# A change to a kernel

A Trainium2 kernel in raw Bass. Each change is traced through the code before it is run; then its result is given, and at the end why.

## The inputs

From the reference program:

~~~python
D_MODEL = 1024
BATCH = 1
SEQ = 256
DEPTH = 1
EPS = 1e-5
ROPE_THETA = 10000.0
GLA_HEADS = 4
GLA_DK = 64
GLA_DV = 128
GLA_GATE_RANK = 16
GLA_GATE_TEMP = 16.0
GLA_CHUNK = 64
GLA_QK = GLA_HEADS * GLA_DK
GLA_V = GLA_HEADS * GLA_DV
DIL_PAIRS = ((128, 1), (512, 4), (2048, 16))
DIL_GROUPS = 3
DIL_HEADS = 4
DIL_HEAD_DIM = 128
DIL_BLOCK = 128
DIL_W = DIL_GROUPS * DIL_HEADS * DIL_HEAD_DIM
DIL_OUT = DIL_HEADS * DIL_HEAD_DIM
N_BRANCHES = 2
MEM_LEN = 256
XATTN_HEADS = 4
XATTN_HEAD_DIM = 128
N_EXPERTS = 32
TOP_K = 4
D_FF = D_MODEL
SWIGLU_ALPHA = 1.702
SWIGLU_LIMIT = 7.0
MOE_BLOCK = 256
IN_SIZES = (GLA_QK, GLA_QK, GLA_V, GLA_V, GLA_GATE_RANK, DIL_W, DIL_W, DIL_W)
D_IN = 2 * GLA_QK + 2 * GLA_V + GLA_GATE_RANK + 3 * DIL_W
kernel_name = "hybrid_gla_dilated_moe_block"
~~~

The reference program's inputs, by name, type and shape:

~~~text
x: float32 [1, 256, 1024]
mem: float32 [1, 256, 1024]
positions: int32 [1, 256]
norm1_g: float32 [1, 1024]
w_in: float32 [1, 1024, 6160]
w_gla_a2: float32 [1, 16, 256]
b_gla_a2: float32 [1, 256]
gla_norm_g: float32 [1, 512]
w_branch_gla: float32 [1, 512, 1024]
w_branch_dil: float32 [1, 512, 1024]
w_branch_gate: float32 [1, 1024, 2048]
b_branch_gate: float32 [1, 2048]
w_mix_out: float32 [1, 1024, 1024]
norm2_g: float32 [1, 1024]
mem_norm_g: float32 [1, 1024]
w_xq: float32 [1, 1024, 512]
w_xkv: float32 [1, 1024, 1024]
w_xo: float32 [1, 512, 1024]
norm3_g: float32 [1, 1024]
w_router: float32 [1, 1024, 32]
b_router: float32 [1, 32]
w_gate: float32 [1, 32, 1024, 1024]
b_gate: float32 [1, 32, 1024]
w_up: float32 [1, 32, 1024, 1024]
b_up: float32 [1, 32, 1024]
w_down: float32 [1, 32, 1024, 1024]
b_down: float32 [1, 32, 1024]
final_norm_g: float32 [1024]
~~~

## The kernel

This version passes the check below. Parts that the changes do not touch are left out, as marked.

~~~python
from contextlib import ExitStack
import numpy as np
import concourse.bass as bass
from concourse import mybir
F32 = mybir.dt.float32
F16 = mybir.dt.float16
I32 = mybir.dt.int32
U32 = mybir.dt.uint32
ALU = mybir.AluOpType
ACT = mybir.ActivationFunctionType
AX = mybir.AxisListType.X
P = 128
T = 256
TT = T // P
D = 1024
C = D // P
M = 256
EPS = 1e-5
# ... lines 19 to 25 left out
E = 32
TOPK = 4
SLOTS = 64
EG = 4
GROUPS = E // EG
ROUNDS = T // SLOTS
LIMIT = 7.0
ALPHA = 1.702
# ... lines 34 to 42 left out
BANKS = 8
# ... lines 44 to 49 left out
FILLS = ["vec"] + [f"x_T{i}" for i in range(4)] + ["q_g", "k_g", "alr", "v_g0", "v_g1", "r_g0", "r_g1", "lg"]
# ... lines 51 to 55 left out
for _h in range(NH):
# ... lines 57 to 59 left out
    else:
        FILLS += [f"pt{_h - 1}{g}" for g in range(NG)]
    if _h == 2:
        FILLS += ["pv0"]
FILLS += ["xk0"] + [f"pt3{g}" for g in range(NG)] + ["pv1"]
for _i in range(2):
    FILLS += [f"bg{2 * _i}", f"bg{2 * _i + 1}", f"bd{2 * _i}", f"bd{2 * _i + 1}"]
# ... lines 67 to 73 stand in the diff
                  "xo0": "xo01", "xo1": "xo11"})
_N = FILLS.index("f_T0")
BANK = {f: i % BANKS if i < _N else (i - _N) % 4 for i, f in enumerate(FILLS)}
TURN = {f: sum(BANK[e] == BANK[f] for e in FILLS[:i]) for i, f in enumerate(FILLS)}
USES = [sum(BANK[f] == b for f in FILLS) for b in range(BANKS)]
def _program(nc, A, out):
    ctx = ExitStack()
    with ctx:
        def sb(name, shape, dt=F32):
            return ctx.enter_context(nc.sbuf_tensor(name, shape, dt))
        def sem(name):
            return ctx.enter_context(nc.semaphore(name))
# ... lines 86 to 88 left out
        reg_m = sb("reg_m", [P, C * T])
        reg_t = sb("reg_t", [P, C * T])
# ... lines 91 to 93 left out
        ident = sb("ident", [P, P])
        tri16 = sb("tri16", [P, P])
        tri_s = sb("tri_s", [P, P])
        ones = sb("ones", [P, P])
        masks = sb("masks", [P, 6, P])
        vT = sb("vT", [P, 44])
        iota_s = sb("iota_s", [P, SLOTS])
        iota_e = sb("iota_e", [P, E])
# ... lines 102 to 108 stand in the diff
        neg_half = sb("neg_half", [P, 4])
        over = sb("over", [P, 1], I32)
        place, gate, mask = route[:, 0], route[:, 1], route[:, 2]
        def region(r, at, *shape):
            n = int(np.prod(shape))
            v = r[:, at:at + n]
            if len(shape) == 1:
                return v
            names = "abcdef"[:len(shape)]
            return v.rearrange(f"p ({' '.join(names)}) -> p {' '.join(names)}",
                               **{k: s for k, s in zip(names[1:], shape[1:])})
# ... lines 120 to 124 left out
        brows = region(ring, at + 6144, 2, D)
        kS = region(ring, at + 9216, 2, TT, NSUB, P)
        S = region(ring, at + 11264, 2, 9 * P)
# ... lines 128 to 138 left out
        def parts(r, at, chunks):
            return r[:, at:at + chunks * T].bitcast(F16).rearrange("p (k c t) -> p k c t", k=2, c=chunks)
        def paired(u):
            return cut[u % EARLY].rearrange("p k (i c n) -> p k i c n", i=2, c=C)
        def rotary_cut(u, part, i):
            src = raw[u % EARLY].rearrange("p (c i n) -> p c i n", c=2 * C, i=2)
            dst = cut[u % EARLY].rearrange("p k (i c n) -> p k i c n", i=2, c=2 * C)
# ... lines 146 to 159 stand in the diff
        alr = region(reg_g, 2048, T)
        w2 = region(reg_g, 2304, T)
        w_alr = region(reg_g, 2560, C, 16)
        w_alr16 = reg_g[:, 3968:4096].bitcast(F16).rearrange("p (k c n) -> p k c n", k=2, c=C)
# ... lines 164 to 178 left out
        gateT = region(reg_o, 1024, T)
# ... lines 180 to 199 left out
        g4 = region(reg_l, 2096, TT, TOPK)
        logit = region(reg_l, 2112, TT, E)
        totals = region(reg_l, 2176, E)
        pt = [ctx.enter_context(nc.psum_tensor(f"bank{b}", [P, 512], F32)) for b in range(BANKS)]
        ld_x = [sem(f"ld_x{t}") for t in range(TT)]
        ld_mem, ld_rows, ld_small, ld_alr, ld_route, ld_late, ld_brows, consts = (sem(n) for n in
            ("ld_mem", "ld_rows", "ld_small", "ld_alr", "ld_route", "ld_late", "ld_brows", "consts"))
        half_ld = [sem(f"half_ld{s}") for s in range(EARLY)]
        w_high, w_low = sem("w_high"), sem("w_low")
        f_high, f_low = sem("f_high"), sem("f_low")
        x_high = sem("x_high")
        alr_cut = sem("alr_cut")
        late_ld = [sem(f"late_ld{s}") for s in range(NSLOT)]
        gu_used, dn_used = sem("gu_used"), sem("dn_used")
        full = [sem(f"full{b}") for b in range(BANKS)]
        free = [sem(f"free{b}") for b in range(BANKS)]
        dve_chain, act_chain, pool_chain = sem("dve_chain"), sem("act_chain"), sem("pool_chain")
        norm_ss, norm_xn = sem("norm_ss"), sem("norm_xn")
        trig_in, trig_out = sem("trig_in"), sem("trig_out")
        mod_ready, masks_ready = sem("mod_ready"), sem("masks_ready")
        th_r, ln_ready, anchors, gla_exp, gla_qk, go_ss = (sem(n) for n in
            ("th_r", "ln_ready", "anchors", "gla_exp", "gla_qk", "go_ss"))
        s_ready, s_exp, s_prob, merged_sum, merged_ready = (sem(n) for n in
            ("s_ready", "s_exp", "s_prob", "merged_sum", "merged_ready"))
        xs_max, xs_exp, xs_prob = sem("xs_max"), sem("xs_exp"), sem("xs_prob")
        top_ready, top_exp, gate_ready, over_ready = (sem(n) for n in
            ("top_ready", "top_exp", "gate_ready", "over_ready"))
        sel_ready, selG_ready, gathered, xg_act, xg_dve, selT_full, selT_act, selT_dve = (sem(n) for n in
            ("sel_ready", "selG_ready", "gathered", "xg_act", "xg_dve", "selT_full", "selT_act", "selT_dve"))
# ... lines 229 to 234 stand in the diff
        def take(eng, name):
            eng.wait_ge(full[BANK[name]], TURN[name] + 1)
            return pt[BANK[name]]
        def emptied(eng, name):
            eng.wait_ge(free[BANK[name]], TURN[name] + 1)
        def chain(eng, s):
            count = [0]
            def link(ins):
                count[0] += 1
                ins.then_inc(s, 1)
                eng.wait_ge(s, count[0])
            return link
        def bc(ap, n):
            return ap.unsqueeze(2).to_broadcast([ap.shape[0], ap.shape[1], n])
        def mid(ap, n):
            return ap.unsqueeze(1).to_broadcast([ap.shape[0], n, ap.shape[1]])
# ... lines 251 to 271 left out
        for q in range(8):
            SRC[f"eg{q}"] = w_gate_br[:, :, q * 256:(q + 1) * 256]
        def slot_of(v):
# ... lines 275 to 282 stand in the diff
            more = eng.value_load(over[0:1, 0:1], min_val=0, max_val=1)
            with eng.If(more > 0):
                with eng.Fori(1, ROUNDS) as r:
# ... lines 286 to 299 stand in the diff
                m, q = ORDER[v % UPE]
                s = slot_of(v)
                src = mats[m][bass.ds(e, 1), :, q * UNIT:(q + 1) * UNIT]
# ... lines 303 to 310 left out
            first = [0]
# ... lines 312 to 337 left out
            def body(n, k):
                for v in range(per):
                    slot_left(v, k * EG)
                    load(v, n * EG + v // UPE)
# ... lines 342 to 357 left out
        def _(pool):
            link = chain(pool, pool_chain)
            roots = [0]
            def root(a, b):
                roots[0] += 1
                pool.wait_ge(root_asked, roots[0])
                pool.tensor_tensor(st[:, a:b], st[:, a:b], neg_half[:, 0:b - a], ALU.pow).then_inc(root_done, 1)
            link(pool.memset(ident[:], 0.0))
            pool.affine_select(out=ident[:], in_=ident[:], compare_op=ALU.not_equal, fill=1.0, base=0,
                               pattern=[[-1, P]], channel_multiplier=1).then_inc(consts, 1)
            link(pool.memset(neg_half[:], -0.5))
            pool.dma_start(w2[0:16, :], A["w_gla_a2"][0]).then_inc(ld_small, 16)
            pool.dma_start(w2[16:17, :], A["b_gla_a2"]).then_inc(ld_small, 16)
            pool.dma_start(invf, A["inv_freq"]).then_inc(ld_small, 16)
            pool.dma_start(pos_i, A["positions"].to_broadcast([P, T])).then_inc(ld_small, 16)
# ... lines 373 to 375 left out
            pool.affine_select(out=tri16[:], in_=tri16[:], compare_op=ALU.is_ge, fill=0.0, base=0,
                               pattern=[[1, P]], channel_multiplier=-1).then_inc(consts, 1)
            link(pool.memset(tri_s[:], 1.0))
            pool.affine_select(out=tri_s[:], in_=tri_s[:], compare_op=ALU.is_gt, fill=0.0, base=0,
                               pattern=[[1, P]], channel_multiplier=-1).then_inc(consts, 1)
            pool.memset(ones[:], 1.0).then_inc(consts, 1)
            pool.memset(alr[0:32, :], 1.0).then_inc(consts, 1)
            pool.memset(kS, 0.0).then_inc(consts, 1)
            pool.iota(iota_s[:], pattern=[[1, SLOTS]], base=0, channel_multiplier=0,
                      allow_small_or_imprecise_dtypes=True).then_inc(consts, 1)
            pool.iota(iota_e[:], pattern=[[1, E]], base=0, channel_multiplier=0,
                      allow_small_or_imprecise_dtypes=True).then_inc(consts, 1)
            pool.iota(diff_i, pattern=[[1, P]], base=T, channel_multiplier=-1).then_inc(consts, 1)
# ... lines 389 to 397 stand in the diff
            pool.wait_ge(mod_ready, 1)
            for m in (1, 3, 5):
                pool.affine_select(out=masks[:, m, :], in_=masks[:, m, :], compare_op=ALU.is_ge, fill=NEG,
# ... lines 401 to 406 left out
            pool.dma_start(b_dn[0:E, :], A["b_down"][0]).then_inc(ld_late, 16)
# ... lines 408 to 414 left out
        def _(act):
            link = chain(act, act_chain)
            for name, at_row, n in (("norm1_g", 0, 8), ("mem_norm_g", 8, 8), ("norm2_g", 16, 8),
                                    ("gla_norm_g", 24, 4), ("b_branch_gate", 28, 16)):
                act.dma_start(rows[at_row:at_row + n, :],
                              A[name][0].rearrange("(c p) -> c p", p=P)).then_inc(ld_rows, 16)
            def copy(dst, src):
                return act.activation(dst, src, ACT.Copy)
            def unscaled(dst, src):
                return act.activation(dst, src, ACT.Copy, scale=1 / WS)
            def free_bank(name):
                return free[BANK[name]]
# ... lines 427 to 441 left out
            def high(dst, src, scale):
                act.activation(dst, src, ACT.Copy, scale=scale).then_inc(x_high, 1)
# ... lines 444 to 447 left out
            def squares(norm, src, junk, t, part, n):
                act.activation(junk[:, t, part * n:(part + 1) * n], src[:, t, part * n:(part + 1) * n], ACT.Square,
                               accum_out=ssq[:, norm, t, part:part + 1]).then_inc(norm_ss, 1)
# ... lines 451 to 458 left out
            act.activation(w_alr16[:, 0], w_alr, ACT.Copy, scale=WS).then_inc(alr_cut, 1)
# ... lines 460 to 463 left out
            for name, dst in (("q_g", qg), ("k_g", kg)):
# ... lines 465 to 468 left out
                unscaled(dst.rearrange("p a b -> p (a b)"), b[:]).then_inc(free_bank(name), 1)
            b = take(act, "alr")
            act.wait_ge(consts, 9)
            act.activation(alr[0:16, :], b[0:16, 0:T], ACT.Copy, scale=1 / WS).then_inc(free_bank("alr"), 1)
# ... lines 473 to 476 left out
            for a in range(2):
                cut_ahead(f"v_g{a}")
                b = take(act, f"v_g{a}")
                unscaled(vg[:, :, a * 256:(a + 1) * 256], two_tiles(b)).then_inc(free_bank(f"v_g{a}"), 1)
# ... lines 481 to 493 left out
            copy(B.rearrange("p a b -> p (a b)"), b[:]).then_inc(free_bank("cum"), 1)
# ... lines 495 to 512 left out
            for g in range(NG):
                for a in range(2):
# ... lines 515 to 517 left out
                    unscaled(vd[:, :, o:o + 256], two_tiles(b)).then_inc(free_bank(f"v_d{g}{a}"), 1)
# ... lines 519 to 521 left out
            for t in range(TT):
                b = take(act, f"go{t}")
                for hd in range(GH):
                    act.activation(og[:, t, hd * P:(hd + 1) * P], b[:, hd * P:(hd + 1) * P], ACT.Square,
                                   accum_out=st[:, 8 + t * 4 + hd:9 + t * 4 + hd]).then_inc(go_ss, 1)
            def softmax_exp(hd):
                act.wait_ge(s_ready, hd + 1)
                for t, (c0, c1) in enumerate(((0, 3 * P), (3 * P, 9 * P))):
                    act.activation(S[:, hd % 2, c0:c1], S[:, hd % 2, c0:c1], ACT.Exp, scale=ATT_SCALE,
                                   bias=st[:, 36 + 2 * (hd % 2) + t:37 + 2 * (hd % 2) + t],
                                   accum_out=st[:, 40 + 2 * (hd % 2) + t:41 + 2 * (hd % 2) + t]).then_inc(s_exp, 1)
            def probs_T(hd):
                for g in range(2):
                    b = take(act, f"pt{hd}{g}")
                    copy(PT[:, hd % 2, g, :], b[:, 0:3 * P]).then_inc(free_bank(f"pt{hd}{g}"), 1)
            def branch_gates(q):
# ... lines 538 to 543 left out
                ins.then_inc(free_bank(f"eg{q}"), 1)
# ... lines 545 to 558 left out
            def x_keys(a):
                cut_ahead(f"xk{a}")
                b = take(act, f"xk{a}")
                unscaled(xk[:, 2 * a:2 * a + 2, :].rearrange("p a b -> p (a b)"), b[:])\
                    .then_inc(free_bank(f"xk{a}"), 1)
# ... lines 564 to 580 left out
            unscaled(xv[:, :, 0:256], two_tiles(b)).then_inc(free_bank("xv0"), 1)
# ... lines 582 to 584 left out
            def x_values(t):
                b = take(act, f"xv1{t}")
                unscaled(xv[:, t, 256:512], b[:, 0:256]).then_inc(free_bank(f"xv1{t}"), 1)
            def x_queries(a):
                b = take(act, f"xq{a}")
                unscaled(xq[:, 2 * a:2 * a + 2, :].rearrange("p a b -> p (a b)"), b[:])\
                    .then_inc(free_bank(f"xq{a}"), 1)
# ... lines 592 to 596 left out
            def x_exp(hd):
                act.wait_ge(xs_max, hd + 1)
                b = pt[BANK[f"xs{hd}"]]
                for t in range(TT):
                    act.activation(xP[:, hd, t, :], b[:, t * M:(t + 1) * M], ACT.Exp, scale=ATT_SCALE,
                                   bias=st[:, 44 + 2 * (hd % 2) + t:45 + 2 * (hd % 2) + t],
                                   accum_out=st[:, 48 + 2 * (hd % 2) + t:49 + 2 * (hd % 2) + t])\
                        .then_inc(xs_exp if t == 0 else free_bank(f"xs{hd}"), 1)
            def x_probs_T(hd):
                b = take(act, f"xt{hd}")
                copy(xPT[:, hd].rearrange("p a b -> p (a b)"), b[:]).then_inc(free_bank(f"xt{hd}"), 1)
# ... lines 608 to 614 left out
            x_probs_T(1)
            x_exp(3)
            x_probs_T(2)
# ... lines 618 to 645 stand in the diff
                        c = 2 * q + i
                        ins = act.activation(xg[:, c, :], pt[2][:, i * T:(i + 1) * T], ACT.Copy,
# ... lines 648 to 655 stand in the diff
                    for i in range(2):
                        act.wait_ge(g_ready, k * 2 * EG + (2 * j + i + 1))
                        act.activation(sg_sb[:, 4 * i:4 * i + 4, :], g_sb[:, 4 * i:4 * i + 4, :], ACT.Sigmoid,
                                       scale=ALPHA).then_inc(sg_ready, 1)
                    act.wait_ge(y_full, k * EG + (j + 1))
                    copy(y, pt[2][:]).then_inc(y_ready, 1)
            expert_groups(act, body)
            for t in range(TT):
                for i in range(2):
                    act.wait_ge(acc_full, 2 * t + i + 1)
                    act.activation(out_sb[:, t, i * 512:(i + 1) * 512], pt[4 + 2 * t + i][:], ACT.Square,
                                   accum_out=st[:, 56 + 2 * t + i:57 + 2 * t + i]).then_inc(fin_ss, 1)
        LINKS = 3 * 2 * EG
        def next_round(dve, r):
            dve.wait_ge(round_chain, r)
            dve.tensor_scalar(place, place, -float(SLOTS), None, ALU.add).then_inc(round_chain, 1)
# ... lines 672 to 674 left out
        def _(dve):
            link = chain(dve, dve_chain)
            roots = [0]
            def rsqrt_mean(dst, src, n):
                dve.tensor_scalar(dst, src, 1.0 / n, EPS, ALU.mult, ALU.add).then_inc(root_asked, 1)
                roots[0] += 1
                dve.wait_ge(root_done, roots[0])
            def free_bank(name):
                return free[BANK[name]]
            squared, halves, highs = [0], [0], [0]
# ... lines 685 to 702 left out
            def low_T(prefix, q, dst, gain):
# ... lines 704 to 709 left out
                ins.then_inc(free_bank(f"{prefix}{q}"), 1)
            def normed(norm, nparts, src, dst, at):
                squared[0] += TT * nparts
                dve.wait_ge(norm_ss, squared[0])
                if nparts == 1:
                    rsqrt_mean(st[:, at:at + 2], ssq[:, norm, :, 0], D)
                else:
                    link(dve.reduce_sum(st[:, at:at + 2], ssq[:, norm, :, 0:nparts], AX))
                    rsqrt_mean(st[:, at:at + 2], st[:, at:at + 2], D)
# ... lines 719 to 724 stand in the diff
            dve.tensor_scalar(vT[:, 24:28], b[:, 24:28], 0.5 / WS, None, ALU.mult)
            dve.tensor_scalar(vT[:, 28:44], b[:, 28:44], 0.5, None, ALU.mult).then_inc(free_bank("vec"), 1)
            emptied(dve, "vec")
# ... lines 728 to 751 left out
            dve.wait_ge(consts, 9)
# ... lines 753 to 762 left out
            for a in range(2):
# ... lines 764 to 767 left out
                dve.scalar_tensor_tensor(v, v, 1.0, b[:].rearrange("p (t n) -> p t n", t=TT), ALU.add, ALU.mult)\
                    .then_inc(free_bank(f"r_g{a}"), 1)
            b = take(dve, "lg")
            dve.wait_ge(ln_ready, 1)
            dve.scalar_tensor_tensor(la.rearrange("p a b -> p (a b)"), b[:], 0.0,
                                     lnz.rearrange("p a b -> p (a b)"), ALU.min, ALU.subtract)\
                .then_inc(free_bank("lg"), 1)
            def rotary(name, dst, before):
# ... lines 776 to 783 left out
                dve.tensor_tensor(dst[:, 1, :], rot[:, 0, 1, :], rot[:, 1, 0, :], ALU.add)\
                    .then_inc(free_bank(name), 1)
# ... lines 786 to 793 left out
            dve.tensor_copy(bT[:].rearrange("p a c e -> p (a c e)"), b[:]).then_inc(free_bank("bias"), 1)
# ... lines 795 to 818 left out
            for hd in range(GH):
# ... lines 820 to 823 left out
                dve.tensor_copy(scT[:, hd, 2 * P:3 * P], b[:, 2 * P:3 * P]).then_inc(free_bank(f"gs{hd}"), 1)
# ... lines 825 to 828 left out
            for t in range(TT):
# ... lines 830 to 836 left out
                ins.then_inc(free_bank(f"go{t}"), 1)
            maskf = masks[:].rearrange("p m s -> p (m s)")
            def scores(hd):
# ... lines 840 to 842 left out
                dve.tensor_tensor_reduce(out=S[:, i, 0:3 * P].rearrange("p (g s) -> p g s", g=NG),
                                         in0=b[:, 0:3 * P].rearrange("p (g s) -> p g s", g=NG),
                                         in1=masks[:, 1::2, :], scale=1.0, scalar=-3e38, op0=ALU.add, op1=ALU.max,
                                         accum_out=st[:, 32:33]).then_inc(free_bank(f"s{hd}0"), 1)
                b = take(dve, f"s{hd}1a")
                dve.tensor_tensor_reduce(out=S[:, i, 3 * P:7 * P], in0=b[:], in1=maskf[:, 0:4 * P], scale=1.0,
                                         scalar=-3e38, op0=ALU.add, op1=ALU.max, accum_out=st[:, 33:34])\
                    .then_inc(free_bank(f"s{hd}1a"), 1)
                b = take(dve, f"s{hd}1b")
                dve.tensor_tensor_reduce(out=S[:, i, 7 * P:9 * P], in0=b[:, 0:2 * P], in1=maskf[:, 4 * P:6 * P],
                                         scale=1.0, scalar=-3e38, op0=ALU.add, op1=ALU.max,
                                         accum_out=st[:, 34:35]).then_inc(free_bank(f"s{hd}1b"), 1)
# ... lines 855 to 865 left out
            def probs_T(hd):
                b = take(dve, f"pt{hd}2")
                dve.tensor_copy(PT[:, hd % 2, 2, :], b[:, 0:3 * P]).then_inc(free_bank(f"pt{hd}2"), 1)
            def out_low(name, dst, a):
                b = take(dve, name)
                low(dst[:, 1, 2 * a:2 * a + 2, :].rearrange("p a b -> p (a b)"), b[:], 1.0,
                    dst[:, 0, 2 * a:2 * a + 2, :].rearrange("p a b -> p (a b)")).then_inc(free_bank(name), 1)
# ... lines 873 to 887 left out
            for i in range(2):
                cut_ahead(f"gla{i}")
                for q in (2 * i, 2 * i + 1):
# ... lines 891 to 894 left out
                    dve.scalar_tensor_tensor(g0, g0, 1.0, b[:], ALU.add, ALU.mult).then_inc(free_bank(f"bg{q}"), 1)
                cut_ahead(f"dil{i}")
                for q in (2 * i, 2 * i + 1):
# ... lines 898 to 900 left out
                    dve.scalar_tensor_tensor(g1, g1, 1.0, b[:], ALU.add, ALU.mult).then_inc(free_bank(f"bd{q}"), 1)
                    emptied(dve, f"bd{q}")
                    dve.tensor_tensor(g0, g0, g1, ALU.add).then_inc(merged_sum, 1)
# ... lines 904 to 906 left out
            for q in range(4):
                cut_ahead(f"mix{q}")
                b = take(dve, f"mix{q}")
                hh = h[:, :, q * 256:(q + 1) * 256]
                dve.scalar_tensor_tensor(hh, b[:].rearrange("p (t n) -> p t n", t=TT), 1 / WS, hh, ALU.mult, ALU.add)\
                    .then_inc(free_bank(f"mix{q}"), 1)
# ... lines 913 to 942 left out
            for n in range(2):
                cut_ahead(f"xo{n}")
                for t in range(TT):
                    b = take(dve, f"xo{n}{t}")
# ... lines 947 to 964 stand in the diff
            for t in range(TT):
                ins = dve.max_index(idx_u[:, t, :], top[:, t, :], logit[:, t, :])
            link(ins)
            link(dve.tensor_copy(idx_f, idx_u[:, :, 0:TOPK]))
            dve.tensor_scalar(st[:, 52:54], top[:, :, 0], -1.0, None, ALU.mult).then_inc(top_ready, 1)
            hot, hot_g = oneh[:, 0:TT * TOPK, :], oneh[:, TT * TOPK:, :]
# ... lines 971 to 992 stand in the diff
                    ins.then_inc(moe_chain, 1)
                    dve.wait_ge(moe_chain, k * LINKS + count[0])
                for t in range(TT):
                    ins = dve.tensor_tensor(sel[:, t, :].rearrange("p (e s) -> p e s", e=EG),
# ... lines 997 to 1002 stand in the diff
                    ins = dve.tensor_tensor(
                        selG[:, t], s4.unsqueeze(2).to_broadcast([P, EG, 2, SLOTS]),
                        gate[:, t, bass.ds(n * EG, EG)].unsqueeze(2).unsqueeze(3).to_broadcast([P, EG, 2, SLOTS]),
                        ALU.mult)
                ins.then_inc(selG_ready, 1)
                for q in (1, 3):
                    dve.wait_ge(gathered, 4 * k + (q + 1))
                    dve.tensor_tensor(xg[:, 2 * q:2 * q + 2, :], pt[3][:].rearrange("p (a b) -> p a b", a=2),
                                      bc(g3[:, 2 * q:2 * q + 2], T), ALU.mult).then_inc(xg_dve, 1)
# ... lines 1012 to 1018 stand in the diff
                        dve.tensor_copy(selT[:, 2:4].rearrange("p e t s -> p (e t s)"), pt[3][:])\
                            .then_inc(selT_dve, 1)
                    for i in range(2):
                        cc = slice(4 * i, 4 * i + 4)
                        up = pt[i][:].rearrange("p (c b s) -> p b c s", c=4, b=2)
                        bias = [bT[:, b, cc, bass.ds(e, 1)].to_broadcast([P, 4, SLOTS]) for b in range(2)]
                        dve.wait_ge(T_full, k * 2 * EG + (2 * j + i + 1))
# ... lines 1026 to 1030 left out
                        dve.scalar_tensor_tensor(l_sb[:, cc, :], l_sb[:, cc, :], 1.0, g_sb[:, cc, :],
                                                 ALU.add, ALU.mult).then_inc(lin_chain, 1)
                        dve.wait_ge(lin_chain, k * 2 * EG + (2 * j + i + 1))
                        dve.wait_ge(sg_ready, k * 2 * EG + (2 * j + i + 1))
# ... lines 1035 to 1050 left out
        def _(pe):
            mm = pe.matmul
            def fill(name):
                if TURN[name]:
                    pe.wait_ge(free[BANK[name]], TURN[name])
                return pt[BANK[name]]
            def filled(ins, name):
                ins.then_inc(full[BANK[name]], 1)
# ... lines 1059 to 1092 left out
            def norm_transposes(prefix, src, count):
                for q in range(4):
                    b = fill(f"{prefix}{q}")
                    for t in range(TT):
                        if q == 0:
                            pe.wait_ge(norm_xn, count - TT + t + 1)
                        for i in range(2):
                            ins = pe.transpose(b[:, i * T + t * P:i * T + (t + 1) * P], src(t, 2 * q + i), ident[:])
                    filled(ins, f"{prefix}{q}")
            pe.wait_ge(consts, 1)
# ... lines 1103 to 1108 left out
            pe.wait_ge(consts, 9)
# ... lines 1110 to 1124 left out
            def rotary_halves(name):
# ... lines 1126 to 1133 left out
                filled(ins, name)
            for g in range(NG):
                for a in range(2):
                    rotary_halves(f"q_d{g}{a}")
            pe.wait_ge(ld_brows, 32)
            b = fill("bias")
# ... lines 1140 to 1146 stand in the diff
            for fc in range(2):
                for t in range(TT):
                    ins = mm(b[:, fc * T + t * P:fc * T + (t + 1) * P], la[:, t, fc * P:(fc + 1) * P], tri16[:],
                             start=True, stop=True)
            filled(ins, "cum")
# ... lines 1152 to 1289 left out
            x_transposes(1)
            x_transposes(2)
            x_out(0)
# ... lines 1293 to 1320 stand in the diff
            filled(mm(b[:, E:2 * E], ones[:], mask[:, 0, :], start=False, stop=True), "pos")
# ... lines 1322 to 1341 stand in the diff
                                ins = mm(pt[2 + q % 2][:, i * T:(i + 1) * T], f16[:, part, t, 2 * q + i, :],
                                         sel[:, t, :], start=(t == 0 and part == 0), stop=(t == TT - 1 and part == 1))
                    ins.then_inc(gathered, 1)
                def scatter(j):
                    pe.wait_ge(y_ready, k * EG + (j + 1))
# ... lines 1347 to 1350 left out
                def scatter_matrices():
                    pe.wait_ge(selG_ready, k + 1)
                    for q in range(2):
                        for i in range(2):
                            for t in range(TT):
                                o = (i * TT + t) * P
                                ins = pe.transpose(pt[2 + q][:, o:o + P],
                                                   selG[:, t, 2 * q + i].rearrange("p a s -> p (a s)"), ident[:])
                        ins.then_inc(selT_full, 1)
                def loaded(v):
                    pe.wait_ge(late_ld[slot_of(v)], k * (16 * per // NSLOT) + 16 * (v // NSLOT + 1))
                    return slot[slot_of(v)].rearrange("p (c n) -> p c n", n=D)
                gather(0)
# ... lines 1364 to 1369 stand in the diff
                        if j == 0:
                            pe.wait_ge((xg_act, xg_dve)[q % 2], 2 * k + (q // 2 + 1))
                        for i in range(2):
# ... lines 1373 to 1379 left out
                        if j == 0 and q == 0:
                            gather(2)
                            gather(3)
# ... lines 1383 to 1391 stand in the diff
                    if j:
                        scatter(j - 1)
                    if j == 0:
                        pe.wait_ge(selT_act, k + 1)
                        pe.wait_ge(selT_dve, k + 1)
                    for q in range(4):
                        w = loaded(v + 8 + q)
                        if q % 2 == 0:
                            pe.wait_ge(act_ready, k * 2 * EG + (2 * j + q // 2 + 1))
                        for i in range(2):
                            c = 2 * q + i
                            for nh in range(2):
                                ins = mm(pt[2][64 * nh:64 * nh + 64, :], actT[:, c, :],
                                         w[:, i, nh * 512:(nh + 1) * 512], start=(c == 0), stop=(c == C - 1))
                        if q < 3:
# ... lines 1407 to 1412 stand in the diff
                for n in range(2):
                    mm(acc[t][n][:], gateT[0:E, t * P:(t + 1) * P], b_dn[0:E, n * 512:(n + 1) * 512],
                       start=False, stop=True).then_inc(acc_full, 1)
# ... lines 1416 to 1419 left out
def kernel(**inputs):
    import concourse.bacc as bacc
    from concourse.bass_utils import run_bass_kernel_spmd
    nc = bacc.Bacc("TRN2", target_bir_lowering=False, num_devices=1)
# ... lines 1424 to 1429 stand in the diff
        A[name] = nc.dram_tensor(f"in_{name}", a.shape, mybir.dt.from_np(a.dtype), kind="ExternalInput").ap()
    out = nc.dram_tensor("out_0", (1, T, D), F32, kind="ExternalOutput").ap()
    _program(nc, A, out)
    r = run_bass_kernel_spmd(nc, [arrays], core_ids=[0])
    return r.results[0]["out_0"]
~~~

## The check

Each version is built for the chip and then run in the instruction-level simulator with its race detector on. The run must end, and the outputs must be finite and agree with the reference within bounds. A version can fail by a data race, a semaphore race, a deadlock, NaN or inf, wrong values, a read of memory that it has not written, or a refusal by the build. The simulator fills memory that was never written with NaN and refuses most reads of bytes that still belong to an earlier tile.

## Change 1, to the kernel above

~~~diff
--- before.py
+++ after.py
@@ -67,7 +67,7 @@
 FILLS += ["xk1"] + [f"mix{q}" for q in range(4)] + ["xv0"] + [f"c_T{i}" for i in range(4)]
 FILLS += ["xv10", "xq0", "xv11", "xq1", "xs0", "xs1", "xs2", "xs3", "xt0", "xt1", "xt2", "xpv0", "xt3", "xpv1"]
 FILLS += [f"xo{n}{t}" for n in range(2) for t in range(TT)]
-FILLS += [f"f_T{i}" for i in range(4)] + ["rt", "pos", "all", "gT"]
+FILLS += [f"f_T{i}" for i in range(4)] + ["rt", "rl", "pos", "all"]
 assert len(set(FILLS)) == len(FILLS)
 LAST_FILL = {k: k for k in HALVES if k in FILLS}
 LAST_FILL.update({"gla0": "bg1", "dil0": "bd1", "gla1": "bg3", "dil1": "bd3", "xv1": "xv11",
@@ -102,7 +102,8 @@
         bT = sb("bT", [P, 2, C, E])
         g3 = sb("g3", [P, C])
         w_rt = sb("w_rt", [P, C, E])
-        b_rt = sb("b_rt", [1, E])
+        b_rt = sb("b_rt", [P, E])
+        fold = sb("fold", [P, E])
         route = sb("route", [P, 3, TT, E])
         st = sb("st", [P, 64])
         ssq = sb("ssq", [P, 4, TT, 4])
@@ -146,14 +147,14 @@
             return dst[:, part, i], src[:, :, i]
         aT = parts(reg_a, 0, C)
         fT = region(reg_a, 0, C, T)
-        f16 = h[:].rearrange("p t d -> p (t d)").bitcast(F16).rearrange("p (k t c n) -> p k t c n", k=2, t=TT, c=C)
+        f16 = reg_m[:].bitcast(F16).rearrange("p (k t c n) -> p k t c n", k=2, t=TT, c=C)
         xg = region(reg_a, 0, C, T)
         memx = region(reg_m, 0, TT, D)
         mergedT = parts(reg_m, 0, C)
-        f = region(reg_m, 0, TT, C, P)
         out_sb = region(reg_m, 0, TT, D)
         memT = parts(reg_t, 0, C)
         hs = region(reg_t, 0, C, P)
+        rtp = region(reg_t, 0, T)
         y = region(reg_t, 1024, 512)
         sel = reg_t[:, 1536:1536 + EG * SLOTS].bitcast(F16).rearrange("p (t n) -> p t n", t=TT)
         xn = region(reg_g, 0, TT, D)
@@ -229,6 +230,7 @@
         h_full, hs_act, hs_dve, T_full, g_ready, sg_ready, act_ready, y_full, y_ready, moe_chain = (sem(n) for n in
             ("h_full", "hs_act", "hs_dve", "T_full", "g_ready", "sg_ready", "act_ready", "y_full", "y_ready",
              "moe_chain"))
+        gT_full, gT_done = sem("gT_full"), sem("gT_done")
         root_asked, root_done = sem("root_asked"), sem("root_done")
         lin_chain, round_chain = sem("lin_chain"), sem("round_chain")
         acc_full, fin_ss, fin_ready, stored = sem("acc_full"), sem("fin_ss"), sem("fin_ready"), sem("stored")
@@ -275,8 +277,9 @@
             return (v + 2 * EARLY) % NSLOT
         block = ctx.enter_context(nc.Block())
         def expert_groups(eng, body, decide=None):
-            with eng.Fori(0, GROUPS) as n:
-                body(n, n)
+            body(0, 0, True)
+            with eng.Fori(1, GROUPS) as n:
+                body(n, n, False)
             if decide:
                 decide()
             eng.wait_ge(over_ready, 1)
@@ -286,14 +289,14 @@
                     if eng.engine == nc.vector.engine:
                         next_round(eng, r)
                     with eng.Fori(0, GROUPS) as n:
-                        body(n, r * GROUPS + n)
+                        body(n, r * GROUPS + n, False)
                 eng.nop()
         @block.sync
         def _(sp):
             xt_src = A["x"][0].rearrange("(t p) d -> p t d", p=P)
             for t in range(TT):
                 sp.dma_start(h[:, t, :], xt_src[:, t, :]).then_inc(ld_x[t], 16)
-            mats = [A[k][0].rearrange("e (p c) n -> e p (c n)", c=C) for k in ("w_gate", "w_up", "w_down")]
+            mats = [A[k] for k in ("w_gate", "w_up", "w_down")]
             ORDER = [(m, q) for q in range(4) for m in (0, 1)] + [(2, q) for q in range(4)]
             UPE = len(ORDER)
             def load(v, e):
@@ -389,9 +392,9 @@
             for i, k in enumerate(("b_gate", "b_up")):
                 pool.dma_start(brows[0:E, i, :], A[k][0]).then_inc(ld_brows, 16)
             pool.dma_start(memx, A["mem"][0].rearrange("(t p) d -> p t d", p=P)).then_inc(ld_mem, 16)
-            pool.dma_start(w_rt[:], A["w_router"][0].rearrange("(p c) e -> p c e", c=C)).then_inc(ld_route, 16)
-            pool.dma_start(b_rt[:], A["b_router"]).then_inc(ld_route, 16)
-            pool.dma_start(g3[:], A["norm3_g"][0].rearrange("(p c) -> p c", c=C)).then_inc(ld_route, 16)
+            pool.dma_start(w_rt[:], A["w_router"]).then_inc(ld_route, 16)
+            pool.dma_start(b_rt[:], A["b_router"].to_broadcast([P, E])).then_inc(ld_route, 16)
+            pool.dma_start(g3[:], A["norm3_g"]).then_inc(ld_route, 16)
             link(pool.memset(masks[:, 0:2, :], 0.0))
             pool.affine_select(out=masks[:, 0, :], in_=masks[:, 0, :], compare_op=ALU.is_ge, fill=NEG, base=0,
                                pattern=[[1, P]], channel_multiplier=-1).then_inc(masks_ready, 1)
@@ -618,28 +621,31 @@
             x_out_T(0)
             x_probs_T(3)
             x_out_T(1)
-            for n in range(2):
-                for t in range(TT):
-                    emptied(act, f"xo{n}{t}")
-                    squares(3, h, xn, t, n, 512)
             act.wait_ge(ld_route, 48)
-            for q in (0, 2):
+            def routed_T(q):
                 b = take(act, f"f_T{q}")
                 for i in range(2):
                     c = 2 * q + i
                     ins = act.activation(fT[:, c, :], b[:, i * T:(i + 1) * T], ACT.Copy, scale=g3[:, c:c + 1])
                 ins.then_inc(free_bank(f"f_T{q}"), 1)
-            for t in range(TT):
-                copy(f16[:, 0, t], f[:, t]).then_inc(f_high, 1)
+            for n in range(2):
+                for t in range(TT):
+                    emptied(act, f"xo{n}{t}")
+                    squares(3, h, xn, t, n, 512)
+                    if (n, t) == (1, 0):
+                        routed_T(0)
+            routed_T(2)
+            act.wait_ge(root_done, 6)
+            for t in range(TT):
+                act.activation(f16[:, 0, t], h[:, t, :].rearrange("p (c n) -> p c n", c=C), ACT.Copy,
+                               scale=st[:, 6 + t:7 + t]).then_inc(f_high, 1)
             act.wait_ge(top_ready, 1)
             for t in range(TT):
                 act.activation(g4[:, t, :], top[:, t, 0:TOPK], ACT.Exp, bias=st[:, 52 + t:53 + t],
                                accum_out=st[:, 54 + t:55 + t]).then_inc(top_exp, 1)
             b = take(act, "all")
             copy(totals, b[:, 0:E]).then_inc(free_bank("all"), 1)
-            b = take(act, "gT")
-            copy(gateT[0:E, :], b[0:E, 0:T]).then_inc(free_bank("gT"), 1)
-            def body(n, k):
+            def body(n, k, first):
                 for q in (0, 2):
                     act.wait_ge(gathered, 4 * k + (q + 1))
                     for i in range(2):
@@ -648,8 +654,11 @@
                                              scale=g3[:, c:c + 1])
                     ins.then_inc(xg_act, 1)
                 for j in range(EG):
+                    if first and j == 1:
+                        act.wait_ge(gT_full, 1)
+                        copy(gateT[0:E, :], pt[3][0:E, 0:T]).then_inc(gT_done, 1)
                     act.wait_ge(h_full, k * EG + (j + 1))
-                    copy(hs[:, :, 0:64], pt[0][:].rearrange("p (q c) -> p c q", c=C)).then_inc(hs_act, 1)
+                    copy(hs[:, 0:4].rearrange("p c q -> p (c q)"), pt[0][:]).then_inc(hs_act, 1)
                     if j == 0:
                         act.wait_ge(selT_full, 2 * k + 1)
                         copy(selT[:, 0:2].rearrange("p e t s -> p (e t s)"), pt[2][:]).then_inc(selT_act, 1)
@@ -719,6 +728,8 @@
                 for t in range(TT):
                     dve.tensor_scalar(dst(t), src(t), st[:, at + t:at + t + 1], None, ALU.mult)\
                         .then_inc(norm_xn, 1)
+            dve.wait_ge(consts, 1)
+            dve.reduce_sum(fold[:], ident[:].rearrange("p (j e) -> p e j", j=4), AX)
             normed(0, 1, lambda t: h[:, t, :], lambda t: xn[:, t, :], 0)
             b = take(dve, "vec")
             dve.tensor_copy(vT[:, 0:24], b[:, 0:24])
@@ -947,18 +958,34 @@
                     hh = h[:, t, n * 512:(n + 1) * 512]
                     dve.scalar_tensor_tensor(hh, b[:], 1 / WS, hh, ALU.mult, ALU.add)\
                         .then_inc(free_bank(f"xo{n}{t}"), 1)
-            normed(3, 2, lambda t: h[:, t, :].rearrange("p (q c) -> p c q", c=C), lambda t: f[:, t], 6)
             dve.wait_ge(ld_route, 48)
-            for q in (1, 3):
+            def routed_T(q):
                 b = take(dve, f"f_T{q}")
                 dve.tensor_tensor(fT[:, 2 * q:2 * q + 2, :], b[:].rearrange("p (a b) -> p a b", a=2),
                                   bc(g3[:, 2 * q:2 * q + 2], T), ALU.mult).then_inc(free_bank(f"f_T{q}"), 1)
-            for t in range(TT):
-                dve.wait_ge(f_high, t + 1)
-                dve.tensor_tensor(f16[:, 1, t], f[:, t], f16[:, 0, t], ALU.subtract).then_inc(f_low, 1)
+            def f_lows(part):
+                cc = slice(4 * part, 4 * part + 4)
+                for t in range(TT):
+                    dve.wait_ge(f_high, t + 1)
+                    hh = h[:, t, :].rearrange("p (c n) -> p c n", c=C)
+                    dve.scalar_tensor_tensor(f16[:, 1, t, cc], hh[:, cc], st[:, 6 + t:7 + t], f16[:, 0, t, cc],
+                                             ALU.mult, ALU.subtract).then_inc(f_low, 1)
+            routed_T(1)
+            squared[0] += TT * 2
+            dve.wait_ge(norm_ss, squared[0])
+            link(dve.reduce_sum(st[:, 6:8], ssq[:, 3, :, 0:2], AX))
+            dve.tensor_scalar(st[:, 6:8], st[:, 6:8], 1.0 / D, EPS, ALU.mult, ALU.add).then_inc(root_asked, 1)
+            roots[0] += 1
+            routed_T(3)
             b = take(dve, "rt")
-            dve.tensor_copy(logit.rearrange("p a b -> p (a b)"), b[:, 0:TT * E]).then_inc(free_bank("rt"), 1)
-            emptied(dve, "rt")
+            dve.tensor_copy(rtp, b[:, 0:T]).then_inc(free_bank("rt"), 1)
+            dve.wait_ge(root_done, roots[0])
+            b = take(dve, "rl")
+            for t in range(TT):
+                ins = dve.scalar_tensor_tensor(logit[:, t, :], b[:, t * E:(t + 1) * E], st[:, 6 + t:7 + t], b_rt[:],
+                                               ALU.mult, ALU.add)
+            ins.then_inc(free_bank("rl"), 1)
+            emptied(dve, "rl")
             for t in range(TT):
                 ins = dve.max(top[:, t, :], logit[:, t, :])
             link(ins)
@@ -971,22 +998,25 @@
             link(dve.tensor_tensor(hot, mid(iota_e[:], TT * TOPK), bc(idx_f.rearrange("p a b -> p (a b)"), E),
                                    ALU.is_equal))
             dve.reduce_sum(mask, hot.rearrange("p (t k) e -> p t e k", t=TT), AX).then_inc(gate_ready, 1)
-            dve.wait_ge(top_exp, 2)
-            link(dve.reciprocal(st[:, 54:56], st[:, 54:56]))
-            link(dve.tensor_tensor(g4, g4, bc(st[:, 54:56], TOPK), ALU.mult))
-            link(dve.tensor_tensor(hot_g, hot, bc(g4.rearrange("p a b -> p (a b)"), E), ALU.mult))
-            dve.reduce_sum(gate, hot_g.rearrange("p (t k) e -> p t e k", t=TT), AX).then_inc(gate_ready, 1)
+            f_lows(0)
             b = take(dve, "pos")
             link(dve.scalar_tensor_tensor(place.rearrange("p a b -> p (a b)"), b[:, 0:TT * E], 1.0,
                                           mask.rearrange("p a b -> p (a b)"), ALU.add, ALU.mult))
             link(dve.tensor_scalar(place, place, -1.0, None, ALU.add))
             dve.memset(st[:, 61:62], 0.0).then_inc(free_bank("pos"), 1)
             dve.memset(st[:, 63:64], 0.0).then_inc(round_chain, 1)
+            def gates_and_lows():
+                f_lows(1)
+                dve.wait_ge(top_exp, 2)
+                link(dve.reciprocal(st[:, 54:56], st[:, 54:56]))
+                link(dve.tensor_tensor(g4, g4, bc(st[:, 54:56], TOPK), ALU.mult))
+                link(dve.tensor_tensor(hot_g, hot, bc(g4.rearrange("p a b -> p (a b)"), E), ALU.mult))
+                dve.reduce_sum(gate, hot_g.rearrange("p (t k) e -> p t e k", t=TT), AX).then_inc(gate_ready, 1)
             def overflow():
                 emptied(dve, "all")
                 link(dve.reduce_max(st[:, 60:61], totals, AX))
                 dve.tensor_scalar(over[:], st[:, 60:61], float(SLOTS), None, ALU.is_gt).then_inc(over_ready, 1)
-            def body(n, k):
+            def body(n, k, first):
                 count = [0]
                 def link2(ins):
                     count[0] += 1
@@ -997,6 +1027,9 @@
                                             bc(place[:, t, bass.ds(n * EG, EG)], SLOTS), mid(iota_s[:], EG),
                                             ALU.is_equal)
                 ins.then_inc(sel_ready, 1)
+                if first:
+                    gates_and_lows()
+                    dve.wait_ge(gate_ready, 2)
                 dve.wait_ge(sel_ready, k + 1)
                 for t in range(TT):
                     s4 = sel[:, t, :].rearrange("p (e s) -> p e s", e=EG)
@@ -1012,7 +1045,7 @@
                 for j in range(EG):
                     e = n * EG + j
                     dve.wait_ge(h_full, k * EG + (j + 1))
-                    dve.tensor_copy(hs[:, :, 64:128], pt[1][:].rearrange("p (q c) -> p c q", c=C))\
+                    dve.tensor_copy(hs[:, 4:8].rearrange("p c q -> p (c q)"), pt[1][:])\
                         .then_inc(hs_dve, 1)
                     if j == 0:
                         dve.wait_ge(selT_full, 2 * k + 2)
@@ -1140,7 +1173,7 @@
             for k in range(2):
                 for c in range(C):
                     o = (k * C + c) * E
-                    ins = pe.transpose(b[:, o:o + E], brows[0:E, k, c::C], ident[0:E, 0:E])
+                    ins = pe.transpose(b[:, o:o + E], brows[0:E, k, c * P:(c + 1) * P], ident[0:E, 0:E])
             filled(ins, "bias")
             b = fill("cum")
             emptied(pe, "lg")
@@ -1293,28 +1326,42 @@
             x_transposes(3)
             emptied(pe, "xv11")
             x_out(1)
+            def residual_T(q):
+                b = fill(f"f_T{q}")
+                for t in range(TT):
+                    emptied(pe, f"xo{q // 2}{t}")
+                    for i in range(2):
+                        c = 2 * q + i
+                        ins = pe.transpose(b[:, i * T + t * P:i * T + (t + 1) * P], h[:, t, c * P:(c + 1) * P], ident[:])
+                filled(ins, f"f_T{q}")
             for n in range(2):
                 w = weights(f"xo{n}")
                 for t in range(TT):
+                    if (n, t) == (1, 1):
+                        residual_T(0)
                     token_major(f"xo{n}{t}", w, oxT, 4, (t,), 512, chunk_ready=None if n or t else pairs_ready("xpv"))
+            for q in range(1, 4):
+                residual_T(q)
+            pe.wait_ge(ld_route, 48)
+            b = fill("rt")
+            for c in range(C):
+                if c % 2 == 0:
+                    emptied(pe, f"f_T{c // 2}")
+                j = c % 4
+                ins = mm(b[32 * j:32 * j + 32, 0:T], w_rt[:, c, :], fT[:, c, :], start=(c < 4), stop=(c >= 4))
+            filled(ins, "rt")
+            emptied(pe, "rt")
+            b = fill("rl")
+            for t in range(TT):
+                ins = mm(b[:, t * E:(t + 1) * E], rtp[:, t * P:(t + 1) * P], fold[:], start=True, stop=True)
+            filled(ins, "rl")
             acc = [[pt[4 + 2 * t + n] for n in range(2)] for t in range(TT)]
             for b in range(4, BANKS):
                 pe.wait_ge(free[b], USES[b])
-            for n in range(2):
-                for t in range(TT):
-                    emptied(pe, f"xo{n}{t}")
+            def residual(t):
+                for n in range(2):
                     mm(acc[t][n][:], ident[:], h[:, t, n * 512:(n + 1) * 512], start=True, stop=False)
-            norm_transposes("f_T", lambda t, c: f[:, t, c, :], 8)
-            pe.wait_ge(ld_route, 48)
-            b = fill("rt")
-            mm(b[:, 0:TT * E], ones[0:1, :], mid(b_rt[:], TT), start=True, stop=False)
-            for c in range(C):
-                if c % 2 == 0:
-                    emptied(pe, f"f_T{c // 2}")
-                for t in range(TT):
-                    ins = mm(b[:, t * E:(t + 1) * E], fT[:, c, t * P:(t + 1) * P], w_rt[:, c, :], start=False,
-                             stop=(c == C - 1 and t == TT - 1))
-            filled(ins, "rt")
+            residual(0)
             pe.wait_ge(gate_ready, 1)
             b = fill("pos")
             mm(b[:, 0:TT * E], tri_s[:], mask.rearrange("p a b -> p (a b)"), start=True, stop=False)
@@ -1322,20 +1369,23 @@
             b = fill("all")
             mm(b[:, 0:E], ones[:], mask[:, 0, :], start=True, stop=False)
             filled(mm(b[:, 0:E], ones[:], mask[:, 1, :], start=False, stop=True), "all")
-            pe.wait_ge(gate_ready, 2)
-            b = fill("gT")
-            for t in range(TT):
-                ins = pe.transpose(b[0:E, t * P:(t + 1) * P], gate[:, t, :], ident[:])
-            filled(ins, "gT")
+            residual(1)
+            def gates_T():
+                pe.wait_ge(gate_ready, 2)
+                for t in range(TT):
+                    ins = pe.transpose(pt[3][0:E, t * P:(t + 1) * P], gate[:, t, :], ident[:])
+                ins.then_inc(gT_full, 1)
             for b in range(4):
                 pe.wait_ge(free[b], USES[b])
             pe.wait_ge(f_low, TT)
             per = 12 * EG
-            def body(n, k):
+            def body(n, k, first):
                 pe.wait_ge(sel_ready, k + 1)
                 def gather(q):
                     if q >= 2:
                         pe.wait_ge((xg_act, xg_dve)[q - 2], 2 * k + 1)
+                        if first:
+                            pe.wait_ge(f_low, 2 * TT)
                     for i in range(2):
                         for t in range(TT):
                             for part in range(2):
@@ -1364,6 +1414,8 @@
                 gather(1)
                 for j in range(EG):
                     v = 12 * j
+                    if first and j == 1:
+                        gates_T()
                     xe = [xg[:, c, j * SLOTS:(j + 1) * SLOTS] for c in range(C)]
                     for q in range(4):
                         wg, wu = loaded(v + 2 * q), loaded(v + 2 * q + 1)
@@ -1383,9 +1435,8 @@
                     ins.then_inc(h_full, 1)
                     if j == 0:
                         scatter_matrices()
-                    pe.wait_ge(hs_act, k * EG + (j + 1))
-                    pe.wait_ge(hs_dve, k * EG + (j + 1))
                     for i in range(2):
+                        pe.wait_ge((hs_act, hs_dve)[i], k * EG + (j + 1))
                         for c in range(4):
                             ins = pe.transpose(pt[i][:, c * P:(c + 1) * P], hs[:, 4 * i + c, :], ident[:])
                         ins.then_inc(T_full, 1)
@@ -1407,6 +1458,8 @@
                             ins.then_inc(dn_used, 1)
                     ins.then_inc(y_full, 1)
                 scatter(EG - 1)
+                if first:
+                    pe.wait_ge(gT_done, 1)
             expert_groups(pe, body)
             pe.wait_ge(ld_late, 16 * 2)
             for t in range(TT):
@@ -1424,6 +1477,11 @@
     arrays, A = {}, {}
     freq = np.float32(10000.0) ** (-np.arange(64, dtype=np.float32) / np.float32(64))
     inputs["inv_freq"] = np.concatenate([freq, freq]).reshape(128, 1).astype(np.float32)
+    for name in ("w_gate", "w_up", "w_down"):
+        w = np.asarray(inputs[name])[0]
+        inputs[name] = w.reshape(E, C, P, D).transpose(0, 2, 1, 3).reshape(E, P, C * D)
+    inputs["w_router"] = np.asarray(inputs["w_router"])[0].reshape(C, P, E).transpose(1, 0, 2)
+    inputs["norm3_g"] = np.asarray(inputs["norm3_g"])[0].reshape(C, P).T
     for name in _INS + ["inv_freq"]:
         a = np.ascontiguousarray(inputs[name])
         arrays[f"in_{name}"] = a
~~~

### Trace

1. Hunks in diff order.
 - FILLS: the tail becomes f_T0..3, rt, rl, pos, all. `b_rt` becomes [P, E] and `fold` is new.
 - `f16` moves from `h` to `reg_m`; `f` is gone; `rtp` is reg_t[0:256].
 - Semaphores gT_full and gT_done are new.
 - `expert_groups` peels group 0 and passes a third argument. `mats`, w_rt and g3 load from new host layouts.
 - ACT: `routed_T`, the f16 high part taken from h, gateT copied at group 0 j=1, plain hs copy.
 - DVE: fold, folded router scale, `f_lows`, `gates_and_lows` inside body, hs copy.
 - PE: contiguous bias transposes, `residual_T`, four-quadrant rt, rl, residual(0/1), `gates_T`, split hs waits.
 - Host: expert weights, router and gain reordered.

2. Feature order. The host makes row c*128+p sit at partition p, chunk c. `f16[:, part, t, 2 * q + i, :]` now holds h columns c*128+n, so xg[:, c] is feature c*128+p. g3 is reshape(C,P).T and matches. The ff side: pt[0] holds columns 0..511, and `hs[:, 0:4]` flattened takes column c*128+q; pt[1] fills chunks 4..7. The bias transpose reads `c * P:(c + 1) * P`, and w_down uses the same host order. UNIT still covers two chunks, since `loaded` views two rows of D. All sides changed together, so the permutation cancels.

3. fold. `ident[:].rearrange("p (j e) -> p e j", j=4)` summed over j gives 1 where p%32 == e. ident is covered by `dve.wait_ge(consts, 1)`, the first pool increment. PE reads fold after `emptied(pe, "rt")`, an increment on a much later DVE instruction. The Trainium skill gives DVE a strict FIFO queue, and the DVE semaphore waits in between close this.

4. rt. Chunk c writes partitions 32j..32j+31 with j=c%4: c=0..3 start, c=4..7 accumulate. Does c=1's start clear c=0's bits? The Trainium skill's PSUM page confines the clear to the bank on the quadrants written, so each quadrant keeps its own group. Starts 0/32/64/96 are legal column tiles. All 128 partitions by 256 columns are written before the copy to rtp. rl sums the quadrants: out[token,e] = sum over p of rtp[p,token]*fold[p,e]. Two independent groups with start=True use columns 0..31 and 32..63; each is complete in one matmul, so clearing bits harms nothing. Logit is raw*rstd + b_rt, and b_rt is on all partitions behind ld_route 48. The mathematics matches the reference.

5. Banks. f_T0..3 are 0..3, rt 0, rl 1, pos 2, all 3, two per bank as before. rt waits for f_T0 freed (ACT), rl for f_T1 (DVE), pos for f_T2, all for f_T3. Every release comes from code that does not wait on the later fill. `residual_T(0)` is issued before xo11: does `fill("f_T0")` wait on bank 0 for xo11? It does only if xo11 has bank 0, that is _N%8 == 1. Lines 51 to 59 hold part of FILLS, so the total cannot be formed; nothing printed shows that value.

6. Early transposes of h. q=0 reads columns 0..255 and waits `emptied(pe, f"xo{q // 2}{t}")`, both xo00 and xo01. q=2,3 wait for xo10 and xo11. DVE's pending xo writes are in columns 512 and above when q=0 runs. Closed.

7. `routed_T(0)` on ACT writes reg_a[0:512] between the squares of xo10 and xo11, while PE may still read oxT for xo11. Does oxT lie in reg_a? Its declaration is left out. The aT queries are finished, because xo follows xq through xs, xt and xpv.

8. Root. DVE issues reduce, link, then the scale with root_asked. `act.wait_ge(root_done, 6)`: neg_half is four wide and the go squares fill st[8:16], which fits two roots there, plus norms 0, mem and 2, making norm3 the sixth. That agrees with the constant, though the intervening calls are left out. DVE waits for its own root count before reading st[6:8].

9. f16 in reg_m. mergedT was last read by the mix matmuls; ACT's write comes after the xo takes, which follow them on PE. h is no longer overwritten, so residual(0) and residual(1) may read it late. out_sb is written from the finished accumulators, after all gathers. Whether a late weight slot lies in reg_m is in lines left out.

10. rtp at reg_t[0:256]. memT readers ended with xv. The next writer is hs, behind h_full, which PE issues after rl. sel starts at 1536. Closed.

11. Low parts. f_lows(0) gives f_low 2, covering chunks 0..3 for gather(0) and gather(1), which read chunks 0..1 and 2..3. f_lows(1) brings it to 4, and gather(2) waits `f_low, 2 * TT` in the first group. Cycle? DVE runs f_lows(1) and the gates before waiting for `gathered`; these need only f_high and top_exp, which ACT gives without PE's expert body. PE's scatter_matrices waits for selG_ready, after the gates. No cycle.

12. Gates. The reduce increments gate_ready to 2, and DVE waits 2 before reading gate for selG. PE's pos and all need only gate_ready 1 and mask. hot, g4 and idx stay live slightly longer, during which ACT may write xg in reg_a; oneh's place is left out. `emptied(dve, "all")` is at decide, after ACT's copy. Closed as far as printed.

13. gates_T writes pt[3][0:32, 0:256] at group 0, j=1. Earlier pt[3] readers: xg_dve for gather(3), and selT_dve, which PE waited for at j=0. ACT waits gT_full 1, copies, and increments gT_done. During j=1..3 PE writes pt[0], pt[1], pt[2] and acc only; before group 1's gather(1) it waits gT_done 1. ACT at j=1 waits for PE, which reached j=1 after y matmuls whose inputs DVE made with the `sg_sb` that ACT supplied at j=0. The PE's gateT read at the end follows gT_done. Closed.

14. Split hs waits. Transposes into pt[0] read hs[:, 0:4] and wait for hs_act, whose copy was the reader of pt[0]; pt[1] pairs with hs_dve. Each wait covers both the data and the bank. The next j's copies follow a later h_full, after these transposes. Closed.

15. Peeling. With n=0 and k=0 the thresholds equal the loop's first trip; Fori starts at 1 with k=n, and overflow rounds pass False. The load queue's `def body(n, k)` keeps two parameters; its call is in lines left out and may have its own loop, so nothing printed contradicts it. ACT, DVE and PE bodies all take three.

16. residual(0) writes banks 4 and 5 after `pe.wait_ge(free[b], USES[b])` for 4..7; residual(1) writes 6 and 7 later, before any scatter. The order within each accumulator is start first, scatter after.

17. Weighing. No printed line yields a certain fault. The riskiest new access is gates_T on pt[3], closed by `pe.wait_ge(selT_dve, k + 1)` and `pe.wait_ge(gT_done, 1)`. What remains open are hidden placements: oxT against the early fT write, xo11's bank, oneh, and the slots against reg_m. The forecast is a pass.

Verdict before the run: it passes the check (chance of passing: 77 in 100).

### Result

The version passed the check. It also gave the right result on a Trainium2 chip.

## Why change 1 passed

A near version failed with a data race:

~~~text
RaceCondition: Single-core race (core 0)
READ(route) without proper synchronization with prior op WRITE(route) which is DVE instruction #337, but this READ is only synchronized with DVE instructions through #336.
Prior Instruction I-2052 : DVE TensorReduce wait:S[dve_chain]>=62 out=[dt.float32@route_set+64:[[192, 128], [1, 64]]] in=[dt.float32@reg_g_set+256:[[4096, 128], [128, 2], [1, 32], [32, 4]]] op=AluOpType.add axis=AxisListType.X  update:S[gate_ready]++1
[cut]
~~~

From that version to this one:

~~~diff
--- before.py
+++ after.py
@@ -659,5 +659,5 @@
                         copy(gateT[0:E, :], pt[3][0:E, 0:T]).then_inc(gT_done, 1)
                     act.wait_ge(h_full, k * EG + (j + 1))
-                    copy(hs[:, :, 0:64], pt[0][:].rearrange("p (c q) -> p c q", c=C)).then_inc(hs_act, 1)
+                    copy(hs[:, 0:4].rearrange("p c q -> p (c q)"), pt[0][:]).then_inc(hs_act, 1)
                     if j == 0:
                         act.wait_ge(selT_full, 2 * k + 1)
@@ -1030,4 +1030,5 @@
                 if first:
                     gates_and_lows()
+                    dve.wait_ge(gate_ready, 2)
                 dve.wait_ge(sel_ready, k + 1)
                 for t in range(TT):
@@ -1045,5 +1046,5 @@
                     e = n * EG + j
                     dve.wait_ge(h_full, k * EG + (j + 1))
-                    dve.tensor_copy(hs[:, :, 64:128], pt[1][:].rearrange("p (c q) -> p c q", c=C))\
+                    dve.tensor_copy(hs[:, 4:8].rearrange("p c q -> p (c q)"), pt[1][:])\
                         .then_inc(hs_dve, 1)
                     if j == 0:
@@ -1384,4 +1385,6 @@
                     if q >= 2:
                         pe.wait_ge((xg_act, xg_dve)[q - 2], 2 * k + 1)
+                        if first:
+                            pe.wait_ge(f_low, 2 * TT)
                     for i in range(2):
                         for t in range(TT):
@@ -1433,7 +1436,6 @@
                     if j == 0:
                         scatter_matrices()
-                    pe.wait_ge(hs_act, k * EG + (j + 1))
-                    pe.wait_ge(hs_dve, k * EG + (j + 1))
                     for i in range(2):
+                        pe.wait_ge((hs_act, hs_dve)[i], k * EG + (j + 1))
                         for c in range(4):
                             ins = pe.transpose(pt[i][:, c * P:(c + 1) * P], hs[:, 4 * i + c, :], ident[:])
~~~

The weak place is the softmax gate on the Vector engine in the first group. `gates_and_lows()` ends with `dve.reduce_sum(gate, ...).then_inc(gate_ready, 1)`, and the next Vector compute instruction is the selG product, which reads `gate[:, t, bass.ds(n * EG, EG)]`. The reduce is not passed through `link`, and `sel_ready` was raised before it, so `dve.wait_ge(sel_ready, k + 1)` says nothing about it. Only the added `dve.wait_ge(gate_ready, 2)` covers that write.

The near version lacks that line. Its message names the write at `route_set+64`, which is `route[:, 1]`, the gate, with update `gate_ready`. It says the read is synchronized only through #336, one short of #337. The reader is cut off; it is likely the selG product.

The rule comes from the message and from the Trainium skill's VectorE page: the same engine's queue order does not make a read after a write safe. In the kernel before the change, the reduce was followed by linked place instructions, whose waits on `dve_chain` come from later Vector instructions and so cover it. Moving the gates inside the body left no such wait between the reduce and its reader. The other new accesses also hold: `pe.wait_ge(f_low, 2 * TT)` guards the second half of the low parts, and `pe.wait_ge(gT_done, 1)` guards `pt[3]`.

The trace in hindsight. The forecast was right. Step 12 closed the decisive read with "DVE waits 2 before reading gate for selG", but gave no reason that `sel_ready` would not do, and step 17 ranked `pt[3]` as riskier. Step 12 is false in "hot, g4 and idx stay live slightly longer": the last read of `idx_f` is the `ALU.is_equal` instruction, ahead of `f_lows(0)`; only `hot` and `g4` are read later. The message puts the one-hot products in `reg_g_set`, apart from `xg` in `reg_a`, which settles that doubt.

Steps 5, 7, 8, 9 and 15 rested partly on left-out lines. The pass settles, for the simulator, that `f_T0` does not wait on an unfilled `xo11` and that the hidden placements do not clash; the separate chip run also gave right results.

To carry over. When a Vector write is moved to just before its Vector reader, check that a semaphore raised by that very write, or by a later Vector compute instruction, is waited on before the read, or that an explicit drain stands between them; a wait on an older semaphore does not cover it.
